# Gated convolution mixer followed by a product-key expert layer

A Trainium2 kernel in raw Bass, and a series of changes to it. Each change is traced through the code, then its result is given.

The kernel streams weight units of 128 columns through a four-slot ring: SP loads `raw`, ACT writes the rounded high part `w_hi`, Pool writes the remainder `w_lo`, and PE forms three products per chunk into `ps_unit`. After the mixer, the vector engine picks 16 key pairs per head and token, and a softmax over them gives `gate`, which PE turns so that the 128 head-and-rank slots lie on partitions. For every token PE multiplies the one-hot `hot_j` by `gated_hi` and `gated_lo`, ACT copies the resulting 128 by 128 gate matrices to `gates_dram`, and these batches are interleaved with the U units, whose activations go to `acts_dram`. The value phase reads both back, multiplies them into `prod_hi` and `prod_lo`, and `collect` adds the V units to `hid` before the final norm. Counting semaphores order all queues, and several stacks of SBUF buffers reuse the same bytes in successive phases.

## The inputs

The reference program's inputs, by name, type and shape:

~~~text
x_prompt: float32 [1, 512, 1024]
x_sample: float32 [1, 32, 1024]
cache_conv_a: float32 [1, 1, 2, 512]
cache_conv_b: float32 [1, 1, 30, 512]
norm_mix_g: float32 [1, 1024]
w_in: float32 [1, 1024, 2560]
conv_a_w: float32 [1, 3, 512]
conv_b_w: float32 [1, 31, 512]
conv_b_b: float32 [1, 512]
conv_norm_g: float32 [1, 512]
conv_norm_b: float32 [1, 512]
out_norm_a_g: float32 [1, 512]
out_norm_b_g: float32 [1, 512]
w_out: float32 [1, 1024, 1024]
norm_ffn_g: float32 [1, 1024]
w_q: float32 [1, 1024, 2048]
sub_keys: float32 [1, 8, 2, 128, 128]
u_experts: float32 [1, 16384, 1024]
v_experts: float32 [1, 16384, 1024]
final_norm_g: float32 [1024]
~~~

## The kernel

This version passes the check below. Parts that the changes do not touch are left out, as marked.

~~~python
from contextlib import ExitStack
import concourse.bass as bass
from concourse import mybir
F32 = mybir.dt.float32
F32R = mybir.dt.float32r
U32 = mybir.dt.uint32
I32 = mybir.dt.int32
F16 = mybir.dt.float16
ALU = mybir.AluOpType
ACT = mybir.ActivationFunctionType
AX_X = mybir.AxisListType.X
P = 128
D = 1024
KC = D // P
T_PROMPT, T_SAMPLE = 512, 32
T = T_PROMPT + T_SAMPLE
HALF = T // 2
WIDTH = 512
WC = WIDTH // P
TAPS_A, TAPS_B = 3, 31
HIST_A, HIST_B = TAPS_A - 1, TAPS_B - 1
PAD_A = 2 * HIST_A + T
PAD_B = 2 * HIST_B + T
HEADS, TOPK, NKEYS = 8, 16, 128
TILES = (T + P - 1) // P
EPS = 1e-6
RING = 4
N_IN, N_OUT, N_Q = 5 * WC, KC, 2 * HEADS
N_U = NKEYS
GROUP = 8
GROUPS = NKEYS // GROUP
N_V = GROUPS * KC
FIRST_OUT = N_IN
FIRST_Q = FIRST_OUT + N_OUT
FIRST_U = FIRST_Q + N_Q
FIRST_V = FIRST_U + N_U
N_UNITS = FIRST_V + N_V
GATE_UP = 2.0 ** 14
GT = 32
GTS = T // GT
BATCH = 4
BATCHES = GT // BATCH
U_BEFORE = 10
U_AFTER = N_U // RING - U_BEFORE - GTS
PARAMS = {}
N_PARAMS = 0
for _name, _n in (("mix_g", KC), ("ffn_g", KC), ("final_g", KC), ("conv_a_w", WC * TAPS_A),
                  ("conv_b_w", WC * TAPS_B), ("conv_b_b", WC), ("conv_norm_g", WC), ("conv_norm_b", WC),
                  ("out_a_g", WC), ("out_b_g", WC), ("hist_a", WC * HIST_A), ("hist_b", WC * HIST_B)):
    PARAMS[_name] = N_PARAMS
    N_PARAMS += _n
CACHE_A = WC * 2 * HIST_A
N_CACHE = CACHE_A + WC * 2 * HIST_B
def build(nc, stream, x_t, params, sub_keys, y_t, caches):
    gates_dram = nc.dram_tensor("gates_dram", (GTS, P, NKEYS, GT), F32, kind="Internal").ap()
    acts_dram = nc.dram_tensor("acts_dram", (N_U, P, T), F32, kind="Internal").ap()
    with ExitStack() as ctx:
        def sb_in(stack, name, shape, dt=F32):
            return stack.enter_context(nc.sbuf_tensor(name, shape, dt))
        def sb(name, shape, dt=F32):
            return sb_in(ctx, name, shape, dt)
        def sem(name):
            return ctx.enter_context(nc.semaphore(name))
        par = sb("par", [P, N_PARAMS])
        hid = sb("hid", [P, KC, T])
        mov_hi = sb("mov_hi", [P, KC, T], F32R)
        mov_lo = sb("mov_lo", [P, KC, T], F32R)
        raw = sb("raw", [P, RING, KC * P])
        w_hi = sb("w_hi", [P, RING, KC * P], F32R)
        w_lo = sb("w_lo", [P, RING, KC * P], F32R)
        ones = sb("ones", [P, P])
        eps = sb("eps", [P, 1])
        iota_i = sb("iota_i", [P, P], I32)
        iota = sb("iota", [P, P])
        ident = sb("ident", [P, P])
        std = sb("std", [P, T])
        rstd = sb("rstd", [P, T])
        cache_out = sb("cache_out", [P, N_CACHE])
        mixer = ExitStack()
        proj = sb_in(mixer, "proj", [P, N_IN, T])
        pad_a = sb_in(mixer, "pad_a", [P, WC, PAD_A])
        pad_b = sb_in(mixer, "pad_b", [P, WC, PAD_B])
        conv = sb_in(mixer, "conv", [P, PAD_B])
        nrm = sb_in(mixer, "nrm", [P, KC, T])
        sq = sb_in(mixer, "sq", [P, KC, T])
        mixer.close()
        act_ring = sb("act_ring", [P, 2, T])
        route = ExitStack()
        keys = sb_in(route, "keys", [P, 2 * HEADS, NKEYS])
        ij = sb_in(route, "ij", [P, 2, TILES, HEADS, TOPK])
        tops = sb_in(route, "tops", [P, TILES * HEADS, TOPK])
        gate = sb_in(route, "gate", [P, TILES * HEADS, TOPK])
        gate_sum = sb_in(route, "gate_sum", [P, TILES * HEADS])
        ij_t = sb_in(route, "ij_t", [P, 2, T])
        gate_t = sb_in(route, "gate_t", [P, T])
        gate_hi = sb_in(route, "gate_hi", [P, T], F16)
        gate_lo = sb_in(route, "gate_lo", [P, T])
        topk = ExitStack()
        scores = sb_in(topk, "scores", [P, HEADS, TILES, 2 * NKEYS])
        q_ring = sb_in(topk, "q_ring", [P, RING, T])
        cur = sb_in(topk, "cur", [P, TILES, 2 * NKEYS])
        best = sb_in(topk, "best", [P, TILES, 2, TOPK])
        best_at = sb_in(topk, "best_at", [P, TILES, 2, TOPK], U32)
        best_at_f = sb_in(topk, "best_at_f", [P, TILES, 2, TOPK])
        top = sb_in(topk, "top", [P, TILES, TOPK])
        pair = sb_in(topk, "pair", [P, TILES, TOPK, TOPK])
        pair_at = sb_in(topk, "pair_at", [P, TILES, TOPK], U32)
        rank_u = sb_in(topk, "rank_u", [P, 2, TILES, TOPK], U32)
        rank = sb_in(topk, "rank", [P, 2, TILES, TOPK])
        topk.close()
        build_g = ExitStack()
        gates = sb_in(build_g, "gates", [P, 2, NKEYS, GT])
        hot_j = sb_in(build_g, "hot_j", [P, 2, BATCH, P], F16)
        hot_i = sb_in(build_g, "hot_i", [P, 2, BATCH, P])
        gated_hi = sb_in(build_g, "gated_hi", [P, 2, BATCH, P], F16)
        gated_lo = sb_in(build_g, "gated_lo", [P, 2, BATCH, P], F16)
        build_g.close()
        route.close()
        values = ExitStack()
        acts_in = sb_in(values, "acts_in", [P, 2, 2, T])
        gates_in = sb_in(values, "gates_in", [P, 2, GTS, GROUP // 2, GT])
        prod = sb_in(values, "prod", [P, T])
        prod_hi = sb_in(values, "prod_hi", [P, 2, GROUP, T], F32R)
        prod_lo = sb_in(values, "prod_lo", [P, 2, GROUP, T], F32R)
        values.close()
        final = ExitStack()
        sq_f = sb_in(final, "sq_f", [P, KC, T])
        y_sb = sb_in(final, "y_sb", [P, KC, T])
        final.close()
        ps_unit = ctx.enter_context(nc.psum_tensor("ps_unit", [P, 4, 512], F32))
        ps_misc = ctx.enter_context(nc.psum_tensor("ps_misc", [P, 4, 512], F32))
        params_in = sem("params_in")
        x_in = sem("x_in")
        keys_in = sem("keys_in")
        raw_in = [sem(f"raw_in{s}") for s in range(RING)]
        hi_made = sem("hi_made")
        lo_made = sem("lo_made")
        unit_done = sem("unit_done")
        act_took = sem("act_took")
        dve_took = sem("dve_took")
        consts_made = sem("consts_made")
        iota_made = sem("iota_made")
        ident_made = sem("ident_made")
        sq_made = sem("sq_made")
        sum_done = sem("sum_done")
        std_made = sem("std_made")
        nrm_made = sem("nrm_made")
        mov_hi_made = sem("mov_hi_made")
        mov_lo_made = sem("mov_lo_made")
        conv_b_made = sem("conv_b_made")
        ya_made = sem("ya_made")
        centred = sem("centred")
        scaled_b = sem("scaled_b")
        silu_made = sem("silu_made")
        cache_made = sem("cache_made")
        cache_saved = sem("cache_saved")
        scores_done = sem("scores_done")
        scores_took = sem("scores_took")
        shifted = sem("shifted")
        exp_made = sem("exp_made")
        gate_made = sem("gate_made")
        turned = sem("turned")
        turned_took = sem("turned_took")
        hot_made = sem("hot_made")
        g_done = sem("g_done")
        g_took = sem("g_took")
        g_saved = [sem(f"g_saved{s}") for s in range(2)]
        act_saved = [sem(f"act_saved{s}") for s in range(RING)]
# ... lines 169 to 175 left out
        def par_col(name, i, n=1):
            return par[:, PARAMS[name] + i:PARAMS[name] + i + n]
        def halves(ap):
            return ap.rearrange("p (a b) -> p a b", a=2)
        def unit_psum(j):
            return ps_unit[:, 2 * (j % 2):2 * (j % 2) + 2, 0:HALF]
        def sum_psum(pair_of_banks):
            return ps_misc[:, 2 * pair_of_banks:2 * pair_of_banks + 2, 0:HALF]
        @block.sync
        def _(sp):
            def load(lap, j):
                if not (isinstance(lap, int) and lap == 0):
                    sp.wait_ge(hi_made, RING * (lap - 1) + j + 1)
                    sp.wait_ge(lo_made, RING * (lap - 1) + j + 1)
                src = stream[bass.ds(RING * lap + j, 1)].rearrange("a p n -> p (a n)")
                sp.dma_start(raw[:, j, :], src).then_inc(raw_in[j], 16)
            def load_acts(half, q):
                for n in (2 * q, 2 * q + 1):
                    sp.wait_ge(act_saved[n], 16 * (half + 1))
                acts = acts_dram[bass.ds(4 * half + 2 * q, 2)].rearrange("e p t -> p e t")
                sp.dma_start(acts_in[:, q], acts).then_inc(acts_back[q], 16)
            def load_gates(pair_lap, s):
                g = gates_dram[:, :, bass.ds(4 * (2 * pair_lap + s), 4), :].rearrange("g p e t -> p g (e t)")
                sp.dma_start(gates_in[:, s].rearrange("p g e t -> p g (e t)"), g).then_inc(gates_back[s], 16)
# ... lines 200 to 216 left out
            def value_lap(pair_lap, s, gates_too=True):
                v = 8 * pair_lap + 4 * s
                sp.wait_ge(prod_made, v + 4)
                if gates_too:
                    load_gates(pair_lap + 1, s)
                load_acts(2 * pair_lap + s + 1, 1)
                for j in range(RING):
                    if j == 2 and gates_too:
                        sp.wait_ge(prod_made, v + 6)
                        load_acts(2 * pair_lap + s + 2, 0)
                    load(2 * pair_lap + s + FIRST_V // RING, j)
# ... lines 228 to 236 left out
        def _(pool):
# ... lines 238 to 244 left out
            def split_low(lap, j):
                pool.wait_ge(raw_in[j], 16 * (lap + 1))
                pool.wait_ge(hi_made, RING * lap + j + 1)
                if not (isinstance(lap, int) and lap == 0):
                    pool.wait_ge(unit_done, RING * (lap - 1) + j + 1)
                nc.gpsimd.tensor_tensor(w_lo[:, j, :], raw[:, j, :], w_hi[:, j, :].bitcast(F32),
                                        ALU.subtract).then_inc(lo_made, 1)
            for j in range(RING):
                split_low(0, j)
# ... lines 254 to 257 left out
        def _(pe):
            def unit(lap, j, hi, lo):
                u = RING * lap + j
                pe.wait_ge(hi_made, u + 1)
                pe.wait_ge(lo_made, u + 1)
                out = unit_psum(j)
                for k in range(KC):
                    for n, (w, m) in enumerate(((w_hi, hi), (w_hi, lo), (w_lo, hi))):
                        for a in range(2):
                            last = nc.tensor.matmul(out[:, a, :], w[:, j, k * P:(k + 1) * P],
                                                    m[:, k, a * HALF:(a + 1) * HALF],
                                                    start=(k == 0 and n == 0), stop=(k == KC - 1 and n == 2))
                last.then_inc(unit_done, 1)
            def channel_sum(src, chunks, to):
                for k in range(chunks):
                    for a in range(2):
                        last = nc.tensor.matmul(sum_psum(to)[:, a, :], ones[:], src(k)[:, a * HALF:(a + 1) * HALF],
                                                start=(k == 0), stop=(k == chunks - 1))
                last.then_inc(sum_done, 1)
# ... lines 277 to 311 left out
            def head_scores(head, s):
                pe.wait_ge(act_took, N_IN + 2 * head + 2)
                if not (isinstance(head, int) and head == 0):
                    pe.wait_ge(scores_took, head)
                for t in range(TILES):
                    n = min(P, T - t * P)
                    for side in range(2):
                        last = nc.tensor.matmul(ps_misc[0:n, t // 2, (t % 2) * 256 + side * P:(t % 2) * 256 + side * P + P],
                                                q_ring[:, 2 * s + side, t * P:t * P + n],
                                                key_view(head, s, side), start=True, stop=True)
                last.then_inc(scores_done, 1)
            def key_view(head, s, side):
                return keys[:, bass.ds(2 * head + side, 1), :].rearrange("p a n -> p (a n)")
# ... lines 325 to 338 left out
            def u_unit(lap, j):
                pe.wait_ge(act_took, N_IN + N_Q + RING * lap + j - 1)
                unit(FIRST_U // RING + lap, j, mov_hi, mov_lo)
            for j in range(RING):
                u_unit(0, j)
                if j == 0:
                    head_scores(HEADS - 1, 1)
            with pe.Fori(1, U_BEFORE) as lap:
                for j in range(RING):
                    u_unit(lap, j)
# ... lines 349 to 351 left out
            for n in range(3):
                if n == 2:
                    pe.wait_ge(turned_took, 1)
                for t in range(TILES):
                    src = ij[:, n, t] if n < 2 else gate[:, t * HEADS:(t + 1) * HEADS]
                    last = nc.tensor.transpose(ps_misc[:, 2 * (n % 2) + t // 4, (t % 4) * P:(t % 4 + 1) * P],
                                               src.rearrange("p h k -> p (h k)"), ident[:])
                last.then_inc(turned, 1)
            pe.wait_ge(turned_took, 3)
            def gate_batch(tg, b):
                n = BATCHES * tg + b
                pe.wait_ge(hot_made, n + 1)
                if not (isinstance(tg, int) and tg == 0 and b < 4):
                    pe.wait_ge(g_took, n - 3)
                for x in range(BATCH):
                    for m, g in enumerate((gated_hi, gated_lo)):
                        last = nc.tensor.matmul(ps_misc[:, b % 4, x * P:(x + 1) * P], hot_j[:, b % 2, x],
                                                g[:, b % 2, x], start=(m == 0), stop=(m == 1))
                last.then_inc(g_done, 1)
            def gate_group(tg):
                for j in range(RING):
                    gate_batch(tg, 2 * j)
                    gate_batch(tg, 2 * j + 1)
                    u_unit(tg + U_BEFORE, j)
            gate_group(0)
            with pe.Fori(1, GTS) as tg:
# ... lines 378 to 381 left out
            def value_group(pair_lap, s):
                g = 2 * pair_lap + s
                pe.wait_ge(prod_made, GROUP * (g + 1))
                for n in range(KC):
                    first = isinstance(pair_lap, int) and pair_lap == 0 and s == 0 and n < 2
                    if not first:
                        pe.wait_ge(dve_took, N_OUT + KC * g + n - 1)
                    unit(FIRST_V // RING + 2 * g + n // RING, n % RING, prod_hi[:, s], prod_lo[:, s])
# ... lines 390 to 398 left out
        def _(act):
            def split_high(lap, j):
                lap, j = lap + j // RING, j % RING
                act.wait_ge(raw_in[j], 16 * (lap + 1))
                if not (isinstance(lap, int) and lap == 0):
                    act.wait_ge(unit_done, RING * (lap - 1) + j + 1)
                nc.scalar.activation(w_hi[:, j, :], raw[:, j, :], ACT.Copy).then_inc(hi_made, 1)
            def take(lap, j, out, func=ACT.Copy):
                act.wait_ge(unit_done, RING * lap + j + 1)
                nc.scalar.activation(halves(out), unit_psum(j), func).then_inc(act_took, 1)
            def root(n, to, scale):
                act.wait_ge(sum_done, n)
                nc.scalar.activation(halves(std[:]), sum_psum(to), ACT.Sqrt, bias=eps[:], scale=scale).then_inc(std_made, 1)
            def mov_high(n0, chunks):
                for n, k in enumerate(chunks):
                    act.wait_ge(nrm_made, n0 + n + 1)
                    nc.scalar.activation(mov_hi[:, k], nrm[:, k], ACT.Copy).then_inc(mov_hi_made, 1)
            act.wait_ge(x_in, 16)
            act.wait_ge(consts_made, 2)
# ... lines 418 to 423 left out
            def mix_unit(lap, j, func):
                split_high(lap, j + 2)
                out = proj[:, bass.ds(RING * lap + j, 1)].rearrange("p a t -> p (a t)")
                take(lap, j, out, func)
            for lap in range(2 * WC // RING):
                for j in range(RING):
                    mix_unit(lap, j, ACT.Sigmoid if j % 2 else ACT.Copy)
            with act.Fori(2 * WC // RING, N_IN // RING) as lap:
                for j in range(RING):
                    mix_unit(lap, j, ACT.Copy)
            for c in range(WC):
                act.wait_ge(ya_made, c + 1)
# ... lines 436 to 444 left out
            for c in range(WC):
                act.wait_ge(scaled_b, c + 1)
                nc.scalar.activation(proj[:, 2 * c + 1], proj[:, 2 * c], ACT.Silu, bias=par_col("conv_norm_b", c),
                                     scale=par_col("conv_norm_g", c)).then_inc(silu_made, 1)
            for c in range(WC):
                act.wait_ge(silu_made, c + 1)
# ... lines 451 to 458 left out
            mov_high(2 * KC, range(KC))
            def take_scores(head):
                act.wait_ge(scores_done, head + 1)
                for b in range(2):
                    nc.scalar.activation(
                        scores[:, bass.ds(head, 1), 2 * b:2 * b + 2, :].rearrange("p a t n -> p (a t n)"),
                        ps_misc[:, b, :], ACT.Copy)
                nc.scalar.activation(
                    scores[0:T_SAMPLE, bass.ds(head, 1), TILES - 1, :].rearrange("p a n -> p (a n)"),
                    ps_misc[0:T_SAMPLE, 2, 0:2 * NKEYS], ACT.Copy).then_inc(scores_took, 1)
            def q_unit(lap, j):
                split_high(FIRST_Q // RING + lap, j + 2)
                take(FIRST_Q // RING + lap, j, q_ring[:, j])
            act.wait_ge(mov_lo_made, 3 * KC)
            act.dma_start(keys[:], sub_keys).then_inc(keys_in, 16)
            for j in range(RING):
                q_unit(0, j)
                if j == 2:
                    take_scores(0)
            with act.Fori(1, N_Q // RING) as lap:
                for j in range(RING):
                    q_unit(lap, j)
                    if j == 0:
                        take_scores(2 * lap - 1)
                    if j == 2:
                        take_scores(2 * lap)
            def spill(lap, j):
                act.wait_ge(act_took, N_IN + N_Q + RING * lap + j + 1)
                dst = acts_dram[bass.ds(RING * lap + j, 1)].rearrange("a p t -> p (a t)")
                act.dma_start(dst, act_ring[:, j % 2]).then_inc(act_saved[j], 16)
            def u_unit(lap, j, first=False, between=None):
                split_high(FIRST_U // RING + lap, j + 2)
                if not first:
                    act.wait_ge(act_saved[(j + 2) % RING], 16 * (lap + j // 2))
                if between:
                    between()
                take(FIRST_U // RING + lap, j, act_ring[:, j % 2], ACT.Gelu)
                spill(lap, j)
            for j in range(RING):
                u_unit(0, j, first=j < 2)
                if j == 0:
                    take_scores(HEADS - 1)
            with act.Fori(1, U_BEFORE) as lap:
                for j in range(RING):
                    u_unit(lap, j)
            act.wait_ge(shifted, 1)
            nc.scalar.activation(gate[:], gate[:], ACT.Exp).then_inc(exp_made, 1)
            for n, dst in enumerate((ij_t[:, 0], ij_t[:, 1], gate_t[:])):
                up = 1.0 if n < 2 else GATE_UP
                act.wait_ge(turned, n + 1)
                nc.scalar.activation(dst[:, 0:T_PROMPT], ps_misc[:, 2 * (n % 2), :], ACT.Copy, scale=up)
                nc.scalar.activation(dst[:, T_PROMPT:T], ps_misc[:, 2 * (n % 2) + 1, 0:T_SAMPLE],
                                     ACT.Copy, scale=up).then_inc(turned_took, 1)
            def take_gates(tg, s, b):
                act.wait_ge(g_done, BATCHES * tg + b + 1)
                nc.scalar.activation(gates[:, s, :, BATCH * b:BATCH * (b + 1)].rearrange("p i t -> p t i"),
                                     ps_misc[:, b % 4, :].rearrange("p (t i) -> p t i", t=BATCH),
                                     ACT.Copy, scale=1.0 / GATE_UP).then_inc(g_took, 1)
            def gate_group(tg, s, first):
                for j in range(RING):
                    def between():
                        if j == 0 and not first:
                            act.wait_ge(g_saved[s], 8 * (tg - s))
                        take_gates(tg, s, 2 * j)
                        take_gates(tg, s, 2 * j + 1)
                    u_unit(U_BEFORE + tg, j, between=between)
                act.wait_ge(g_took, BATCHES * (tg + 1))
                dst = gates_dram[bass.ds(tg, 1)].rearrange("a p i t -> p (a i t)")
                act.dma_start(dst, gates[:, s].rearrange("p i t -> p (i t)")).then_inc(g_saved[s], 16)
            gate_group(0, 0, True)
            gate_group(1, 1, True)
            with act.Fori(1, GTS // 2) as pair_lap:
                gate_group(2 * pair_lap, 0, False)
                gate_group(2 * pair_lap + 1, 1, False)
            gate_group(GTS - 1, 0, False)
            with act.Fori(N_U // RING - U_AFTER, N_U // RING) as lap:
                for j in range(RING):
                    u_unit(lap, j)
            with act.Fori(FIRST_V // RING, N_UNITS // RING - 1) as lap:
                for j in range(RING):
                    split_high(lap, j + 2)
            for j in range(2):
                split_high(N_UNITS // RING - 1, j + 2)
            for n in range(KC):
                act.wait_ge(dve_took, N_OUT + N_V - KC + n + 1)
                nc.scalar.activation(sq_f[:, n], hid[:, n], ACT.Square).then_inc(sq_made, 1)
            root(7, 0, 1.0 / D)
            for k in range(KC):
                act.wait_ge(y_made, k + 1)
                act.dma_start(y_t[:, k, :], y_sb[:, k]).then_inc(y_saved, 16)
        @block.vector
        def _(dve):
            count = {"n": 0, "loop": 0}
            def step(ins):
                ins.then_inc(dve_step, 1)
                count["n"] += 1
            def settle():
                dve.wait_ge(dve_step, count["n"] + count["loop"])
            def settle_for_max():
                settle()
                dve.sem_inc(dve_step, 1)
                count["n"] += 1
            def norm_chunks(n_std, src, gains, chunks):
                dve.wait_ge(std_made, n_std)
                step(nc.vector.reciprocal(rstd[:], std[:]))
                settle()
                for k in chunks:
                    nc.vector.scalar_tensor_tensor(out=nrm[:, k], in0=src(k), scalar=gains(k), in1=rstd[:],
                                                   op0=ALU.mult, op1=ALU.mult).then_inc(nrm_made, 1)
            def mov_low(n0, chunks):
                for n, k in enumerate(chunks):
                    dve.wait_ge(mov_hi_made, n0 + n + 1)
                    dve.wait_ge(nrm_made, n0 + n + 1)
                    nc.vector.tensor_tensor(mov_lo[:, k], nrm[:, k], mov_hi[:, k].bitcast(F32),
                                            ALU.subtract).then_inc(mov_lo_made, 1)
            dve.wait_ge(params_in, 16)
            nc.vector.memset(pad_a[:, :, 0:HIST_A], 0.0)
            nc.vector.memset(pad_b[:, :, 0:HIST_B], 0.0)
            nc.vector.tensor_copy(pad_a[:, :, HIST_A + T_PROMPT:2 * HIST_A + T_PROMPT],
                                  par_col("hist_a", 0, WC * HIST_A).rearrange("p (c n) -> p c n", c=WC))
            step(nc.vector.tensor_copy(pad_b[:, :, HIST_B + T_PROMPT:2 * HIST_B + T_PROMPT],
                                       par_col("hist_b", 0, WC * HIST_B).rearrange("p (c n) -> p c n", c=WC)))
            dve.wait_ge(x_in, 16)
            norm_chunks(1, lambda k: hid[:, k], lambda k: par_col("mix_g", k), range(KC))
            mov_low(0, range(KC))
            def causal_conv(pad, hist, taps, weight, bias, out, c):
                n = hist + T
                acc = conv[:, 0:n]
                if bias is None:
                    step(nc.vector.tensor_scalar(acc, pad[:, c, 0:n], weight(0), None, ALU.mult))
                else:
                    step(nc.vector.tensor_scalar(acc, pad[:, c, 0:n], weight(0), bias, ALU.mult, ALU.add))
                settle()
                for k in range(1, taps - 1):
                    step(nc.vector.scalar_tensor_tensor(out=acc, in0=pad[:, c, k:k + n], scalar=weight(k), in1=acc,
                                                        op0=ALU.mult, op1=ALU.add))
                    settle()
                for at, to, m in ((0, 0, T_PROMPT), (T_PROMPT + hist, T_PROMPT, T_SAMPLE)):
                    last = nc.vector.scalar_tensor_tensor(
                        out=out[:, to:to + m], in0=pad[:, c, at + taps - 1:at + taps - 1 + m],
                        scalar=weight(taps - 1), in1=conv[:, at:at + m], op0=ALU.mult, op1=ALU.add)
                return last
            for c in range(WC):
                dve.wait_ge(act_took, 2 * c + 2)
                nc.vector.tensor_tensor(pad_b[:, c, HIST_B:HIST_B + T_PROMPT], proj[:, 2 * c, 0:T_PROMPT],
                                        proj[:, 2 * c + 1, 0:T_PROMPT], ALU.mult)
                step(nc.vector.tensor_tensor(pad_b[:, c, 2 * HIST_B + T_PROMPT:PAD_B], proj[:, 2 * c, T_PROMPT:T],
                                             proj[:, 2 * c + 1, T_PROMPT:T], ALU.mult))
                settle()
                causal_conv(pad_b, HIST_B, TAPS_B, lambda k: par_col("conv_b_w", c * TAPS_B + k), par_col("conv_b_b", c),
                            proj[:, 2 * c], c).then_inc(conv_b_made, 1)
            for c in range(WC):
                h, cc, b = (proj[:, 2 * WC + 3 * c + n] for n in range(3))
                dve.wait_ge(act_took, 2 * WC + 3 * c + 3)
                nc.vector.tensor_tensor(pad_a[:, c, HIST_A:HIST_A + T_PROMPT], h[:, 0:T_PROMPT], cc[:, 0:T_PROMPT], ALU.mult)
                step(nc.vector.tensor_tensor(pad_a[:, c, 2 * HIST_A + T_PROMPT:PAD_A], h[:, T_PROMPT:T],
                                             cc[:, T_PROMPT:T], ALU.mult))
                settle()
                step(causal_conv(pad_a, HIST_A, TAPS_A, lambda k: par_col("conv_a_w", c * TAPS_A + k), None, h, c))
                settle()
                nc.vector.tensor_tensor(h, h, b, ALU.mult).then_inc(ya_made, 1)
            for pad, hist, at in ((pad_a, HIST_A, 0), (pad_b, HIST_B, CACHE_A)):
                out = cache_out[:, at:at + WC * 2 * hist].rearrange("p (c s n) -> p c s n", c=WC, s=2)
                nc.vector.tensor_copy(out[:, :, 0, :], pad[:, :, T_PROMPT:T_PROMPT + hist])
                last = nc.vector.tensor_copy(out[:, :, 1, :], pad[:, :, 2 * hist + T - hist:2 * hist + T])
            last.then_inc(cache_made, 1)
# ... lines 625 to 628 left out
            for c in range(WC):
                nc.vector.tensor_tensor(proj[:, 2 * c], proj[:, 2 * c], mean, ALU.subtract).then_inc(centred, 1)
            norm_chunks(2, lambda c: proj[:, 2 * WC + 3 * c], lambda c: par_col("out_a_g", c), range(WC))
            mov_low(KC, range(WC))
# ... lines 633 to 654 left out
            LOWEST = -3.0e38
            with dve.Fori(0, HEADS) as head:
                PER_HEAD = 27
# ... lines 658 to 684 left out
                shape = [P, TILES, TOPK, TOPK]
                step(nc.vector.tensor_tensor(pair[:], best[:, :, 0, :].unsqueeze(3).broadcast_to(shape),
                                             best[:, :, 1, :].unsqueeze(2).broadcast_to(shape), ALU.add))
                settle_for_max()
                tile_pairs = [pair[:, t].rearrange("p a b -> p (a b)") for t in range(TILES)]
# ... lines 690 to 703 left out
                    last = nc.vector.max_index(pair_at[:, t, 8:16], top[:, t, 8:16], tile_pairs[t])
                step(last)
                settle()
                spare = cur[:].rearrange("p t (a b) -> p t a b", b=TOPK)
                nc.vector.tensor_copy(tops[:].rearrange("p (t h) k -> p t h k", h=HEADS)[:, :, bass.ds(head, 1), :]
                                      .rearrange("p t a k -> p t (a k)"), top[:])
                nc.vector.tensor_scalar(rank_u[:, 0], pair_at[:], 4, None, ALU.logical_shift_right)
                nc.vector.tensor_scalar(rank_u[:, 1], pair_at[:], TOPK - 1, None, ALU.bitwise_and)
                step(nc.vector.tensor_copy(best_at_f[:], best_at[:]))
                settle()
                step(nc.vector.tensor_copy(rank[:], rank_u[:]))
                settle()
                for s, buf in ((0, pair[:]), (1, spare)):
                    last = nc.vector.tensor_tensor(buf, rank[:, s].unsqueeze(3).broadcast_to(shape),
                                                   iota[:, 0:TOPK].unsqueeze(1).unsqueeze(1).broadcast_to(shape),
                                                   ALU.is_equal)
                step(last)
                settle()
                for s, buf in ((0, pair[:]), (1, spare)):
                    last = nc.vector.tensor_tensor(buf, buf, best_at_f[:, :, s].unsqueeze(2).broadcast_to(shape),
                                                   ALU.mult)
                step(last)
                settle()
                for s, buf in ((0, pair[:]), (1, spare)):
                    last = nc.vector.tensor_reduce(
                        ij[:, s, :, bass.ds(head, 1), :].rearrange("p t a k -> p t (a k)"), buf, AX_X, ALU.add)
                step(last)
                settle()
                while count["n"] - start < PER_HEAD:
                    dve.sem_inc(dve_step, 1)
                    count["n"] += 1
                assert count["n"] - start == PER_HEAD, count["n"] - start
            count["n"] = start + HEADS * PER_HEAD
            count["loop"] = 0
            settle()
            rows = [P, TILES * HEADS, TOPK]
            nc.vector.tensor_tensor(gate[:], tops[:], tops[:, :, 0:1].broadcast_to(rows),
                                    ALU.subtract).then_inc(shifted, 1)
            dve.wait_ge(exp_made, 1)
            step(nc.vector.tensor_reduce(gate_sum[:], gate[:], AX_X, ALU.add))
            settle()
            step(nc.vector.reciprocal(gate_sum[:], gate_sum[:]))
            settle()
            nc.vector.tensor_tensor(gate[:], gate[:], gate_sum[:].unsqueeze(2).broadcast_to(rows),
                                    ALU.mult).then_inc(gate_made, 1)
            dve.wait_ge(turned_took, 3)
            step(nc.vector.tensor_copy(gate_hi[:], gate_t[:]))
            settle()
            step(nc.vector.tensor_tensor(gate_lo[:], gate_t[:], gate_hi[:], ALU.subtract))
            settle()
            hots = [P, BATCH, P]
            def hot_batch(tg, b):
                n, s = BATCHES * tg + b, b % 2
                if not (isinstance(tg, int) and tg == 0 and b < 2):
                    dve.wait_ge(g_done, n - 1)
                at = bass.ds(BATCH * n, BATCH)
                keys_of = iota[:].unsqueeze(1).broadcast_to(hots)
                nc.vector.tensor_tensor(hot_i[:, s], ij_t[:, 0, at].unsqueeze(2).broadcast_to(hots), keys_of,
                                        ALU.is_equal).then_inc(dve_step, 1)
                nc.vector.tensor_tensor(hot_j[:, s], ij_t[:, 1, at].unsqueeze(2).broadcast_to(hots), keys_of,
                                        ALU.is_equal)
                dve.wait_ge(dve_step, hot_start + n + 1)
                nc.vector.tensor_tensor(gated_hi[:, s], hot_i[:, s], gate_hi[:, at].unsqueeze(2).broadcast_to(hots),
                                        ALU.mult)
                nc.vector.tensor_tensor(gated_lo[:, s], hot_i[:, s], gate_lo[:, at].unsqueeze(2).broadcast_to(hots),
                                        ALU.mult).then_inc(hot_made, 1)
            hot_start = count["n"]
            for b in range(BATCHES):
                hot_batch(0, b)
            with dve.Fori(1, GTS) as tg:
                for b in range(BATCHES):
                    hot_batch(tg, b)
            count["n"] += GTS * BATCHES
            prod_start = count["n"]
            def product(pair_lap, s, e):
                g = 2 * pair_lap + s
                n = GROUP * g + e
                half, x = e // 4, e % 4
                if x == 0:
                    dve.wait_ge(gates_back[half], 16 * (g + 1))
                if x % 2 == 0:
                    dve.wait_ge(acts_back[x // 2], 16 * (2 * g + half + 1))
                if not (isinstance(n, int) and n == 0):
                    dve.wait_ge(prod_made, n)
                p = prod[:]
                nc.vector.tensor_tensor(p.rearrange("p (g t) -> p g t", g=GTS),
                                        acts_in[:, x // 2, x % 2].rearrange("p (g t) -> p g t", g=GTS),
                                        gates_in[:, half, :, x, :], ALU.mult).then_inc(dve_step, 1)
                dve.wait_ge(dve_step, prod_start + 2 * n + 1)
                nc.vector.tensor_copy(prod_hi[:, s, e], p).then_inc(dve_step, 1)
                dve.wait_ge(dve_step, prod_start + 2 * n + 2)
                nc.vector.tensor_tensor(prod_lo[:, s, e], p, prod_hi[:, s, e].bitcast(F32),
                                        ALU.subtract).then_inc(prod_made, 1)
            def collect(pair_lap, s, n):
                g = 2 * pair_lap + s
                dve.wait_ge(unit_done, FIRST_V + KC * g + n + 1)
                nc.vector.tensor_tensor(halves(hid[:, n]), halves(hid[:, n]), unit_psum(n), ALU.add).then_inc(dve_took, 1)
            for e in range(GROUP):
                product(0, 0, e)
            with dve.Fori(0, GROUPS // 2 - 1) as pair_lap:
                for s in range(2):
                    for n in range(KC):
                        product(pair_lap + s, 1 - s, n)
                        collect(pair_lap, s, n)
            for n in range(KC):
                product(GROUPS // 2 - 1, 1, n)
                collect(GROUPS // 2 - 1, 0, n)
            for n in range(KC):
                collect(GROUPS // 2 - 1, 1, n)
            count["n"] += 2 * N_U
            dve.wait_ge(dve_took, N_OUT + N_V)
# ... lines 815 to 820 left out
def kernel(x_prompt, x_sample, cache_conv_a, cache_conv_b, norm_mix_g, w_in, conv_a_w, conv_b_w, conv_b_b,
# ... lines 822 to 826 left out
    def columns(w):
        w = np.asarray(w).reshape(KC, P, -1, P)
        return w.transpose(2, 1, 0, 3).reshape(-1, P, KC * P)
    def per_channel(a, chunks):
        a = np.asarray(a).reshape(chunks, P, -1)
        return a.transpose(1, 0, 2).reshape(P, -1)
# ... lines 833 to 848 left out
    ins = [nc.dram_tensor(name, a.shape, mybir.dt.from_np(a.dtype), kind="ExternalInput").ap()
           for name, a in arrays.items()]
    y_t = nc.dram_tensor("y_t", (P, KC, T), F32, kind="ExternalOutput").ap()
    caches = nc.dram_tensor("caches", (P, N_CACHE), F32, kind="ExternalOutput").ap()
    build(nc, *ins, y_t, caches)
    got = run_bass_kernel_spmd(nc, [arrays], core_ids=[0]).results[0]
    y = got["y_t"].transpose(2, 1, 0).reshape(T, D)
    def cache(at, hist, which):
        c = got["caches"][:, at:at + WC * 2 * hist].reshape(P, WC, 2, hist)[:, :, which]
        return np.ascontiguousarray(c.transpose(2, 1, 0).reshape(1, 1, hist, WIDTH))
    return (np.ascontiguousarray(y[:T_PROMPT])[None], np.ascontiguousarray(y[T_PROMPT:])[None],
            cache(0, HIST_A, 0), cache(CACHE_A, HIST_B, 0), cache(0, HIST_A, 1), cache(CACHE_A, HIST_B, 1))
~~~

## The check

Each version is built for the chip and then run in the instruction-level simulator with its race detector on. The run must end, and the outputs must be finite and agree with the reference within bounds. A version can fail by a data race (a PSUM bank conflict among them), a semaphore race, a deadlock, NaN or inf, wrong values, a read of memory that it has not written, or a refusal by the build. The simulator fills memory that was never written with NaN and refuses most reads of bytes that still belong to an earlier tile.

## Change 1, to the kernel above

~~~diff
--- before.py
+++ after.py
@@ -110,10 +110,10 @@
         topk.close()
         build_g = ExitStack()
         gates = sb_in(build_g, "gates", [P, 2, NKEYS, GT])
-        hot_j = sb_in(build_g, "hot_j", [P, 2, BATCH, P], F16)
+        hot_j = sb_in(build_g, "hot_j", [P, 2, BATCH, P], F32R)
         hot_i = sb_in(build_g, "hot_i", [P, 2, BATCH, P])
-        gated_hi = sb_in(build_g, "gated_hi", [P, 2, BATCH, P], F16)
-        gated_lo = sb_in(build_g, "gated_lo", [P, 2, BATCH, P], F16)
+        gated_hi = sb_in(build_g, "gated_hi", [P, 2, BATCH, P], F32R)
+        gated_lo = sb_in(build_g, "gated_lo", [P, 2, BATCH, P], F32R)
         build_g.close()
         route.close()
         values = ExitStack()
~~~

The change declares `hot_j`, `gated_hi` and `gated_lo` as `F32R` instead of `F16`, leaving `gate_hi` in `F16`. Two things are to be checked: whether the larger `build_g` buffers overlay only bytes of other stacks that the semaphores order against them, and whether the `gate_batch` matmuls take operands of accepted types whose `gated_hi` and `gated_lo` parts still sum to the gate.

Per partition `gates` takes 32768 bytes, and `hot_j`, `hot_i`, `gated_hi` and `gated_lo` now take 4096 each, so `build_g` grows from 43008 to 49152. In `topk` it lies over `scores` (40960) and `q_ring` (8704), which end at 49664; `cur` stays clear. The last `q_ring` reads signal `scores_done`; ACT awaits that in `take_scores(HEADS - 1)` ahead of its `turned_took` increments, and `dve.wait_ge(turned_took, 3)` precedes every `hot_batch`.

Above the 28384 bytes of `route`, `build_g` now ends at 77536, inside slot 0 of `prod_lo` (63104 to 80512). The old buffers already lay under `prod_hi` and this slot. Its first write follows `dve.wait_ge(gates_back[half], 16 * (g + 1))`, and the further elements follow on the same queue. That load reads every group of `gates_dram`, and each group is saved after `act.wait_ge(g_took, BATCHES * (tg + 1))`, so after PE has read its batches; SP's wait for the saves is among the lines left out, and the passing kernel already needs it. Of the mixer stack, `build_g` now also reaches the start of `sq`, whose sums ACT awaits in `root` ahead of the `std_made` that the vector queue needs for its norms, long before any `hot_batch`.

`gate_batch` now pairs F32R with F32R, as `unit` does. `hot_i` is 0 or 1, so `gated_hi` carries `gate_hi` and `gated_lo` carries `gate_lo`, in four-byte floats instead of two-byte ones. The factor `GATE_UP` is a power of two and is still removed. The gates keep their values.

Verdict: it passes the check.

Result: the version passed the check.

## Change 2, to the kernel above

~~~diff
--- before.py
+++ after.py
@@ -93,7 +93,7 @@
         gate_sum = sb_in(route, "gate_sum", [P, TILES * HEADS])
         ij_t = sb_in(route, "ij_t", [P, 2, T])
         gate_t = sb_in(route, "gate_t", [P, T])
-        gate_hi = sb_in(route, "gate_hi", [P, T], F16)
+        gate_hi = sb_in(route, "gate_hi", [P, T], F32R)
         gate_lo = sb_in(route, "gate_lo", [P, T])
         topk = ExitStack()
         scores = sb_in(topk, "scores", [P, HEADS, TILES, 2 * NKEYS])
~~~

The change declares `gate_hi` as `F32R` instead of `F16`, leaving its readers and the `F16` buffers `gated_hi` and `gated_lo` as they are. Two things are to be checked: whether the vector instructions that read `gate_hi` without a bitcast are accepted and see its stored value, and whether `gated_hi` and `gated_lo` together keep `gate_t` to the accuracy that the bounds ask.

`nc.vector.tensor_copy(gate_hi[:], gate_t[:])` writes the buffer; the subtraction into `gate_lo` and the product into `gated_hi` read it, on the same queue and after `settle()`. An F32R element is four bytes in fp32 layout: the kernel reads `mov_hi` and `prod_hi` through `.bitcast(F32)`, which moves no bits. The VectorE page of the Trainium skill gives FP32 internal compute, so a read without the bitcast sees the same number. The buffer grows from 1088 to 2176 bytes and shifts `topk` and `build_g` together, so of `topk` `build_g` still covers only `scores` and 2048 bytes of `q_ring`; its end, 72480 bytes above the start of `route`, stays inside slot 0 of `prod_lo` (63104 to 80512), as before.

A softmax gate is at most 1, so `gate_t` is at most 16384, below the F16 maximum of 65504. `gated_hi` rounds `gate_hi` to 11 significant bits, a relative error of up to 2^-11. `gate_lo` holds `gate_t` minus the unrounded `gate_hi`, so that error is not recovered. With the factor 2^14, gates down to 2^-28 remain normal F16 numbers. The loss is about 0.05 percent of a gate, a small lowering of precision.

Verdict: it passes the check.

Result: the version passed the check.

## Change 3, to the kernel above

~~~diff
--- before.py
+++ after.py
@@ -513,7 +513,7 @@
                 act.wait_ge(g_done, BATCHES * tg + b + 1)
                 nc.scalar.activation(gates[:, s, :, BATCH * b:BATCH * (b + 1)].rearrange("p i t -> p t i"),
                                      ps_misc[:, b % 4, :].rearrange("p (t i) -> p t i", t=BATCH),
-                                     ACT.Copy, scale=1.0 / GATE_UP).then_inc(g_took, 1)
+                                     ACT.Copy).then_inc(g_took, 1)
             def gate_group(tg, s, first):
                 for j in range(RING):
                     def between():
~~~

The change drops `scale=1.0 / GATE_UP` from the copy in `take_gates`, so `gates` receives what `ps_misc` holds. Two things are to be checked: whether the factor that `gate_t` carries is undone between `ps_misc` and the sum that `collect` adds to `hid`, and whether the values passing through `gates_dram` into `prod_hi` and `prod_lo` stay finite and accurate enough for the bounds.

`up = 1.0 if n < 2 else GATE_UP` multiplies `gate_t` by 2^14 = 16384. `gate_hi` and `gate_lo` split that number, `hot_batch` multiplies both by 0 or 1, and `gate_batch` sums them, so `ps_misc` holds 16384 times the gate. The copy in `take_gates` now has no scale. From there `act.dma_start` writes `gates_dram`, `load_gates` fills `gates_in`, `product` multiplies it with `acts_in`, `unit` multiplies by the values, and `collect` adds `unit_psum(n)` to `hid` with `ALU.add`. None of these lines divides, so the factor reaches `hid` whole.

Eight heads of gates that each sum to 1 give at most 131072, far inside fp32 range, and a power of two leaves the relative accuracy of `prod_hi` plus `prod_lo` alone. The values are finite and precise, but they are 16384 times too large.

The expert term swamps the residual in `hid`. `root(7, 0, 1.0 / D)` takes the mean square of that sum, so normalising shrinks the residual's share and cannot restore the proportion. The normalised output is wrong, while the caches, copied earlier from `pad_a` and `pad_b`, are untouched.

Verdict: it gives wrong values.

Result: the version gave wrong values.

~~~text
output 0 (1, 512, 1024): relative error 1.327e+00 (under 2e-2 is asked for); farthest at (0, 295, 12): -1.562544584274292 for 5.013402938842773
output 1 (1, 32, 1024): relative error 1.325e+00 (under 2e-2 is asked for); farthest at (0, 22, 698): 3.1047518253326416 for -2.200511932373047
output 2 (1, 1, 2, 512): relative error 7.432e-06 (under 2e-2 is asked for); farthest at (0, 0, 0, 82): 5.780259132385254 for 5.780312538146973
output 3 (1, 1, 30, 512): relative error 2.891e-06 (under 2e-2 is asked for); farthest at (0, 0, 28, 285): 2.824619770050049 for 2.8246357440948486
output 4 (1, 1, 2, 512): relative error 7.707e-06 (under 2e-2 is asked for); farthest at (0, 0, 0, 404): 6.112379550933838 for 6.112447261810303
[cut]
~~~

## Change 4, on top of change 1

~~~diff
--- before.py
+++ after.py
@@ -5,7 +5,6 @@
 F32R = mybir.dt.float32r
 U32 = mybir.dt.uint32
 I32 = mybir.dt.int32
-F16 = mybir.dt.float16
 ALU = mybir.AluOpType
 ACT = mybir.ActivationFunctionType
 AX_X = mybir.AxisListType.X
@@ -35,12 +34,11 @@
 FIRST_U = FIRST_Q + N_Q
 FIRST_V = FIRST_U + N_U
 N_UNITS = FIRST_V + N_V
-GATE_UP = 2.0 ** 14
 GT = 32
 GTS = T // GT
 BATCH = 4
 BATCHES = GT // BATCH
-U_BEFORE = 10
+U_BEFORE = 7
 U_AFTER = N_U // RING - U_BEFORE - GTS
 PARAMS = {}
 N_PARAMS = 0
@@ -93,7 +91,7 @@
         gate_sum = sb_in(route, "gate_sum", [P, TILES * HEADS])
         ij_t = sb_in(route, "ij_t", [P, 2, T])
         gate_t = sb_in(route, "gate_t", [P, T])
-        gate_hi = sb_in(route, "gate_hi", [P, T], F16)
+        gate_hi = sb_in(route, "gate_hi", [P, T], F32R)
         gate_lo = sb_in(route, "gate_lo", [P, T])
         topk = ExitStack()
         scores = sb_in(topk, "scores", [P, HEADS, TILES, 2 * NKEYS])
@@ -504,16 +502,15 @@
             act.wait_ge(shifted, 1)
             nc.scalar.activation(gate[:], gate[:], ACT.Exp).then_inc(exp_made, 1)
             for n, dst in enumerate((ij_t[:, 0], ij_t[:, 1], gate_t[:])):
-                up = 1.0 if n < 2 else GATE_UP
                 act.wait_ge(turned, n + 1)
-                nc.scalar.activation(dst[:, 0:T_PROMPT], ps_misc[:, 2 * (n % 2), :], ACT.Copy, scale=up)
+                nc.scalar.activation(dst[:, 0:T_PROMPT], ps_misc[:, 2 * (n % 2), :], ACT.Copy)
                 nc.scalar.activation(dst[:, T_PROMPT:T], ps_misc[:, 2 * (n % 2) + 1, 0:T_SAMPLE],
-                                     ACT.Copy, scale=up).then_inc(turned_took, 1)
+                                     ACT.Copy).then_inc(turned_took, 1)
             def take_gates(tg, s, b):
                 act.wait_ge(g_done, BATCHES * tg + b + 1)
                 nc.scalar.activation(gates[:, s, :, BATCH * b:BATCH * (b + 1)].rearrange("p i t -> p t i"),
                                      ps_misc[:, b % 4, :].rearrange("p (t i) -> p t i", t=BATCH),
-                                     ACT.Copy, scale=1.0 / GATE_UP).then_inc(g_took, 1)
+                                     ACT.Copy).then_inc(g_took, 1)
             def gate_group(tg, s, first):
                 for j in range(RING):
                     def between():
@@ -749,7 +746,7 @@
             dve.wait_ge(turned_took, 3)
             step(nc.vector.tensor_copy(gate_hi[:], gate_t[:]))
             settle()
-            step(nc.vector.tensor_tensor(gate_lo[:], gate_t[:], gate_hi[:], ALU.subtract))
+            step(nc.vector.tensor_tensor(gate_lo[:], gate_t[:], gate_hi[:].bitcast(F32), ALU.subtract))
             settle()
             hots = [P, BATCH, P]
             def hot_batch(tg, b):
@@ -763,7 +760,7 @@
                 nc.vector.tensor_tensor(hot_j[:, s], ij_t[:, 1, at].unsqueeze(2).broadcast_to(hots), keys_of,
                                         ALU.is_equal)
                 dve.wait_ge(dve_step, hot_start + n + 1)
-                nc.vector.tensor_tensor(gated_hi[:, s], hot_i[:, s], gate_hi[:, at].unsqueeze(2).broadcast_to(hots),
+                nc.vector.tensor_tensor(gated_hi[:, s], hot_i[:, s], gate_hi[:, at].bitcast(F32).unsqueeze(2).broadcast_to(hots),
                                         ALU.mult)
                 nc.vector.tensor_tensor(gated_lo[:, s], hot_i[:, s], gate_lo[:, at].unsqueeze(2).broadcast_to(hots),
                                         ALU.mult).then_inc(hot_made, 1)
~~~

The change removes `GATE_UP` and its two scalings, makes `gate_hi` `F32R` with bitcasts at its reads, and lowers `U_BEFORE` from 10 to 7. Two things are to be checked: whether `gated_hi` and `gated_lo` represent the unscaled `gate_t` within the bounds, and whether all queues still agree on the order of `u_unit` laps and gate groups so that every semaphore wait can be met.

`gate_hi` is `gate_t` rounded to F32R, and `gate_lo` subtracts `gate_hi[:].bitcast(F32)`, the stored number, so it is the remainder. `hot_i` is 0 or 1, so `gated_hi`, also F32R, carries `gate_hi` unchanged, and `gated_lo` rounds only the remainder. All four bytes have fp32 layout and its exponent range, so small gates need no upscaling. Both scalings leave together, so `gates` holds the plain gate. The wider `gate_hi` moves `topk` and `build_g` up together by 1088 bytes; `build_g` then ends at 78624, still inside slot 0 of `prod_lo`.

With `U_BEFORE` at 7, `U_AFTER` becomes 32 - 7 - 17 = 8. ACT runs lap 0, laps 1 to 6, laps 7 to 23 with the 17 gate groups, and 24 to 31: 32 laps, each once. PE uses the same name in `pe.Fori(1, U_BEFORE)` and `u_unit(tg + U_BEFORE, j)`, so batches 2j and 2j+1 precede unit j there, as `between()` on ACT expects.

ACT's `act.wait_ge(shifted, 1)` depends on the vector head loop, whose last scores ACT takes in lap 0, ahead of lap 1. Waits in `u_unit`, `spill` and `split_high` count by lap number, and those in `gate_batch` by `tg`. The earlier start therefore leaves every wait reachable.

Verdict: it passes the check.

Result: the version passed the check.

## Change 5, to the kernel above

~~~diff
--- before.py
+++ after.py
@@ -504,11 +504,10 @@
             act.wait_ge(shifted, 1)
             nc.scalar.activation(gate[:], gate[:], ACT.Exp).then_inc(exp_made, 1)
             for n, dst in enumerate((ij_t[:, 0], ij_t[:, 1], gate_t[:])):
-                up = 1.0 if n < 2 else GATE_UP
                 act.wait_ge(turned, n + 1)
-                nc.scalar.activation(dst[:, 0:T_PROMPT], ps_misc[:, 2 * (n % 2), :], ACT.Copy, scale=up)
+                nc.scalar.activation(dst[:, 0:T_PROMPT], ps_misc[:, 2 * (n % 2), :], ACT.Copy)
                 nc.scalar.activation(dst[:, T_PROMPT:T], ps_misc[:, 2 * (n % 2) + 1, 0:T_SAMPLE],
-                                     ACT.Copy, scale=up).then_inc(turned_took, 1)
+                                     ACT.Copy).then_inc(turned_took, 1)
             def take_gates(tg, s, b):
                 act.wait_ge(g_done, BATCHES * tg + b + 1)
                 nc.scalar.activation(gates[:, s, :, BATCH * b:BATCH * (b + 1)].rearrange("p i t -> p t i"),
~~~

The change removes the `up` scaling (1.0 for `ij_t`, `GATE_UP` for `gate_t`) from the copies into `ij_t` and `gate_t`, while `take_gates` keeps `scale=1.0 / GATE_UP`. Two things are to be checked: whether `gates` leaves `take_gates` at the scale that `product` and `collect` need, and whether the `F16` buffers `gate_hi`, `gated_hi` and `gated_lo` hold the unscaled gates accurately enough.

The copies into `gate_t` now pass the softmax gate as it is, at most 1. `gate_hi` and `gate_lo` split it, `hot_batch` selects with 0 or 1, and `gate_batch` sums both parts, so `ps_misc` holds the plain gate. `take_gates` still copies with `scale=1.0 / GATE_UP`, which is 2^-14, so `gates` holds the gate divided by 16384. `load_gates`, `product`, `unit` and `collect` contain no factor that raises it again. The expert term added to `hid` is 16384 times too small.

In F16 a gate of at least 2^-14 is rounded by at most 2^-11 of itself, and smaller ones sit on a grid of 2^-24. The largest of 16 softmax gates is at least 1/16, so the weights that matter are held well even where `gated_lo` falls among the subnormals. This place would cost precision only.

The missing factor therefore decides. `hid` is left as essentially the residual and mixer sum, and `root(7, 0, 1.0 / D)` normalises it without the expert contribution. The normalised output is wrong; the caches come from `pad_a` and `pad_b`, before any gate exists.

Verdict: it gives wrong values.

Result: the version gave wrong values.

~~~text
output 0 (1, 512, 1024): relative error 1.212e-01 (under 2e-2 is asked for); farthest at (0, 97, 234): 1.445245385169983 for 2.094759225845337
output 1 (1, 32, 1024): relative error 1.250e-01 (under 2e-2 is asked for); farthest at (0, 1, 812): -0.9832867980003357 for -1.5477761030197144
output 2 (1, 1, 2, 512): relative error 7.432e-06 (under 2e-2 is asked for); farthest at (0, 0, 0, 82): 5.780259132385254 for 5.780312538146973
output 3 (1, 1, 30, 512): relative error 2.891e-06 (under 2e-2 is asked for); farthest at (0, 0, 28, 285): 2.824619770050049 for 2.8246357440948486
output 4 (1, 1, 2, 512): relative error 7.707e-06 (under 2e-2 is asked for); farthest at (0, 0, 0, 404): 6.112379550933838 for 6.112447261810303
[cut]
~~~
